# A change to a kernel

A Trainium2 kernel in raw Bass. Each change is traced through the code before it is run; then its result is given, and at the end why.

## The inputs

From the reference program:

~~~python
D_MODEL = 1024
BATCH = 1
SEQ = 512
DEPTH = 2
N_MIXERS = 2
N_LAYERS_A = (DEPTH + 1) // 2
N_LAYERS_B = DEPTH // 2
A_CHUNK = 128
A_D_FFN = 4 * D_MODEL
A_WIDTH = A_D_FFN // 2
A_GROUPS = 8
A_GROUP_DIM = A_WIDTH // A_GROUPS
B_HEAD_DIM = 64
B_HEADS = D_MODEL // (2 * B_HEAD_DIM)
B_V_DIM = 2 * B_HEAD_DIM
Q_BLOCK = 128
REL_BUCKETS = 32
REL_MAX_DISTANCE = 128
FFN_DIM = ((8 * D_MODEL // 3 + 127) // 128) * 128
CONV_WIDTH = 3
DEEPNORM_ALPHA = (2 * DEPTH) ** 0.25
DEEPNORM_BETA = (8 * DEPTH) ** -0.25
LN_EPS = 1e-5
kernel_name = "hybrid_gmlp_diffattn_convffn_deepnorm"
_drawn_inputs = setup_inputs
def setup_inputs(seed: int = 0) -> dict:
    key = jax.random.key(seed)
    ks = jax.random.split(key, 20)
    nrm = jax.random.normal
    f32 = jnp.float32
    x = nrm(ks[0], (BATCH, SEQ, D_MODEL), f32)
    positions = jnp.broadcast_to(jnp.arange(SEQ, dtype=jnp.int32)[None], (BATCH, SEQ))
    rel_bias_table = 0.5 * nrm(ks[1], (REL_BUCKETS, B_HEADS), f32)
    a_w_in = nrm(ks[2], (N_LAYERS_A, D_MODEL, A_D_FFN), f32) * D_MODEL ** -0.5
    a_norm_g = 1.0 + 0.02 * nrm(ks[3], (N_LAYERS_A, A_WIDTH), f32)
    a_norm_b = 0.02 * nrm(ks[4], (N_LAYERS_A, A_WIDTH), f32)
    a_w_s = nrm(ks[5], (N_LAYERS_A, A_GROUPS, A_CHUNK, A_CHUNK), f32) * A_CHUNK ** -0.5
    a_b_s = 1.0 + 0.1 * nrm(ks[6], (N_LAYERS_A, A_GROUPS, A_CHUNK), f32)
    a_w_out = nrm(ks[7], (N_LAYERS_A, A_WIDTH, D_MODEL), f32) * (A_WIDTH ** -0.5 * DEEPNORM_BETA)
    b_w_qkv = nrm(ks[8], (N_LAYERS_B, D_MODEL, 3 * D_MODEL), f32) * D_MODEL ** -0.5
    b_lambda = 0.1 * nrm(ks[9], (N_LAYERS_B, 4, B_HEAD_DIM), f32)
    b_subln_g = 1.0 + 0.02 * nrm(ks[10], (N_LAYERS_B, B_V_DIM), f32)
    b_w_out = nrm(ks[11], (N_LAYERS_B, B_HEADS * B_V_DIM, D_MODEL), f32) * (D_MODEL ** -0.5 * DEEPNORM_BETA)
    f_w_in = nrm(ks[12], (DEPTH, D_MODEL, 2 * FFN_DIM), f32) * D_MODEL ** -0.5
    f_conv_w = nrm(ks[13], (DEPTH, CONV_WIDTH, FFN_DIM), f32) * CONV_WIDTH ** -0.5
    f_conv_b = 0.02 * nrm(ks[14], (DEPTH, FFN_DIM), f32)
    f_w_down = nrm(ks[15], (DEPTH, FFN_DIM, D_MODEL), f32) * (FFN_DIM ** -0.5 * DEEPNORM_BETA)
    ln_g = 1.0 + 0.02 * nrm(ks[16], (DEPTH, 2, D_MODEL), f32)
    ln_b = 0.02 * nrm(ks[17], (DEPTH, 2, D_MODEL), f32)
    return {"x": x, "positions": positions, "rel_bias_table": rel_bias_table,
            "a_w_in": a_w_in, "a_norm_g": a_norm_g, "a_norm_b": a_norm_b,
            "a_w_s": a_w_s, "a_b_s": a_b_s, "a_w_out": a_w_out,
            "b_w_qkv": b_w_qkv, "b_lambda": b_lambda, "b_subln_g": b_subln_g,
            "b_w_out": b_w_out, "f_w_in": f_w_in, "f_conv_w": f_conv_w,
            "f_conv_b": f_conv_b, "f_w_down": f_w_down, "ln_g": ln_g, "ln_b": ln_b}
def setup_inputs(seed=0):
    import zlib
    import numpy as np
    out = dict(_drawn_inputs(seed))
    spreads = {}
    factors = {'a_norm_g': 32.455,
     'a_norm_b': 32.93,
     'b_lambda': 8.0,
     'b_subln_g': 22.298,
     'f_conv_b': 8.0,
     'a_b_s': 3.555}
    for name, (base, spread) in spreads.items():
        noise = np.random.default_rng([zlib.crc32(name.encode()), seed]).standard_normal(out[name].shape)
        drawn = base * np.exp(spread * noise) if base else spread * noise
        out[name] = __import__('jax').numpy.asarray(drawn.astype(out[name].dtype))
    for name, factor in factors.items():
        out[name] = (out[name] * factor).astype(out[name].dtype)
    return out
~~~

## The kernel

This version passes the check below. Parts that the changes do not touch are left out, as marked.

~~~python
import math
from contextlib import ExitStack
import concourse.bass as bass
from concourse import mybir
P = 128
NB = 512
UC = 2048
F32 = mybir.dt.float32
F32R = mybir.dt.float32r
I32 = mybir.dt.int32
ALU = mybir.AluOpType
ACT = mybir.ActivationFunctionType
# ... lines 13 to 25 left out
def encoder_kernel(nc, x, positions, rel_bias_table, a_w_in, a_norm_g, a_norm_b, a_w_s, a_b_s,
                   a_w_out, b_w_qkv, b_lambda, b_subln_g, b_w_out, f_w_in, f_conv_w, f_conv_b,
                   f_w_down, ln_g, ln_b, bounds, out):
    S, D = x.shape[1], x.shape[2]
    TB = S // P
    KD = D // P
# ... lines 32 to 34 left out
    H = rel_bias_table.shape[1]
# ... lines 36 to 42 left out
    NCP = f_conv_w.shape[1] + 1
    SPAN = 2 * S
    U_AV = 0
    U_AU = U_AV + WIDTH * KD // UC
    U_AO = U_AU + WIDTH * KD // UC
    U_F = [U_AO + MA * D // UC, 0]
    U_D = [U_F[0] + 2 * FF * KD // UC, 0]
# ... lines 50 to 53 left out
    U_V67 = U_QK1 + H - 1
    U_BO = U_V67 + 1
    U_F[1] = U_BO + D * KD // UC
    U_D[1] = U_F[1] + 2 * FF * KD // UC
# ... lines 58 to 61 left out
    KB = 1024
# ... lines 63 to 66 left out
    xt_hi = at("xt_hi", 16 * KB, [P, KD, S], F32R)
    xt_lo = at("xt_lo", 32 * KB, [P, KD, S], F32R)
# ... lines 69 to 75 left out
    R_U = 120 * KB
# ... lines 77 to 98 left out
    o_rs = at("o_rs", R_U + 66 * KB, [P, S])
# ... lines 100 to 135 left out
    ones = tiny("ones", [P, P], F32R)
# ... lines 137 to 146 left out
    eps_col = tiny("eps_col", [P, 1])
# ... lines 148 to 166 left out
    with ExitStack() as ctx:
        bank = [ctx.enter_context(nc.psum_tensor(f"bank{b}", [P, NB], F32)) for b in range(8)]
# ... lines 169 to 183 left out
        lam_step, dist_step, flag_done, tab_done = sem("lam_step"), sem("dist_step"), sem("flag_done"), sem("tab_done")
        v_mm, v_act, v_stats, v_mean, v_var, v_rstd = (sem("v_mm"), sem("v_act"), sem("v_stats"), sem("v_mean"),
                                                       sem("v_var"), sem("v_rstd"))
        v_scaled, v_gain, v_ready, vs_hi_done, vs_lo_done = (sem("v_scaled"), sem("v_gain"), sem("v_ready"),
                                                             sem("vs_hi_done"), sem("vs_lo_done"))
        y_half = sem("y_half")
        u_mm, mix_mm, u_act, y_biased, y_done = sem("u_mm"), sem("mix_mm"), sem("u_act"), sem("y_biased"), sem("y_done")
        gate_mm, up_mm, tap_mid, tap_left, tap_right, gelu_done, act_done = (
            sem("gate_mm"), sem("up_mm"), sem("tap_mid"), sem("tap_left"), sem("tap_right"), sem("gelu_done"),
            sem("act_done"))
        bv_mm, bv_hi_done, bv_lo_done = sem("bv_mm"), sem("bv_hi_done"), sem("bv_lo_done")
        q_mm, k_mm, qk_hi_done, qk_lo_done = sem("q_mm"), sem("k_mm"), sem("qk_hi_done"), sem("qk_lo_done")
        sc_mm, sc_done, exp_done = sem("sc_mm"), sem("sc_done"), sem("exp_done")
        rs_done, c1_done, p0_done, mixp_done = sem("rs_done"), sem("c1_done"), sem("p0_done"), sem("mixp_done")
        at_mm, at_hi_done, at_lo_done = sem("at_mm"), sem("at_hi_done"), sem("at_lo_done")
        pv_mm, sq_hi_done, sq_lo_done, ms_mm, ln_done, rs_o_done, o_done = (
            sem("pv_mm"), sem("sq_hi_done"), sem("sq_lo_done"), sem("ms_mm"), sem("ln_done"), sem("rs_o_done"),
            sem("o_done"))
        by_dist_stored, bias_stored, general_stored = sem("by_dist_stored"), sem("bias_stored"), sem("general_stored")
        bias_landed = [sem(f"bias_landed{t}") for t in range(TB)]
        g_step, bias_made = sem("g_step"), sem("bias_made")
# ... lines 205 to 219 stand in the diff
        def hi_of(u):
            if u in (U_BO + 2, U_BO + 3):
                h = H // 2 * (u - U_BO - 2)
                return val_hi[:, h:h + H // 2, :, :].rearrange("p h t n -> p (h t n)")
            if u + 1 in AFTER_OUT or u == U_QK0:
                return x_hi[:, :]
            if u + 2 in AFTER_OUT:
                return y_hi[:, :]
            return w_hi[:, u % 2, :]
        def lo_of(u):
            if u in (U_BO + 2, U_BO + 3):
                h = H // 2 * (u - U_BO - 2)
                return val_lo[:, h:h + H // 2, :, :].rearrange("p h t n -> p (h t n)")
            if u + 1 in AFTER_OUT or u == U_QK0:
                return x_lo[:, :]
            if u + 2 in AFTER_OUT:
                return y_lo[:, :]
            return w_lo[:, u % 2, :]
        def rows_of(u0, j):
            if u0 + j == U_BO + 3:
# ... lines 240 to 254 left out
        def _(sp):
# ... lines 256 to 260 left out
            def cols(w, c, n, k0=0, nk=KD):
# ... lines 262 to 264 left out
            def load_ln(n):
                l, j = n // 2, n % 2
                sp.wait_ge(rows_ready, TB * n) if n else sp.wait_ge(y_done, MA)
                if n == 2:
                    sp.wait_ge(sc_done, 2 * TB * H)
# ... lines 270 to 282 left out
            def load_tokens_side(w, c0, u0, n, done=0):
                for g in range(done // 2, n // 2):
                    for j in range(2):
                        u = u0 + 2 * g + j
                        load_unit(u, cols(w, c0 + NB * g, NB, KD // 2 * j, KD // 2), dst=raw(u, NB))
# ... lines 288 to 322 left out
            def load_bias(h):
                for t in range(TB):
                    if h:
                        sp.wait_ge(sc_done, 2 * TB * (h - 1) + 2 * t + 2)
# ... lines 327 to 338 left out
            load_unit(U_V67, cols(b_w_qkv[0], 2 * D + NB + 2 * P, 2 * P), dst=raw(U_V67, 2 * P))
            load_bias(H - 1)
            load_rows_of(b_w_out[0], U_BO, U_F[1] - U_BO, 2)
# ... lines 342 to 352 left out
        def landed_count(u):
            same = [v for v in range(2 + u % 2, u + 1, 2)]
            return 16 * sum(2 if v == U_QK0 or U_QK1 <= v < U_V67 else 1 for v in same)
        @block.scalar
        def _(act_e):
            def weights(u, i=None, step=0, per=16):
                more = (lambda k: i * k) if step else (lambda k: 0)
                act_e.wait_ge(w_landed[u % 2], landed_count(u) + more(per * step // 2))
                if u in (U_BO + 2, U_BO + 3):
                    act_e.wait_ge(pv_mm, H // 2 * (u - U_BO - 1))
                elif u in (U_F[0] - 2, U_F[0] - 1):
                    act_e.wait_ge(bias_made, 1)
                elif u == U_QK0:
                    act_e.wait_ge(w_used, U_BV)
                elif u in AFTER_OUT or u - 1 in AFTER_OUT:
                    act_e.wait_ge(w_used, u - 3)
                elif u >= 2 and u + 1 not in AFTER_OUT and u + 2 not in AFTER_OUT:
                    act_e.wait_ge(w_used, u - 1 + more(step))
                act_e.copy(hi_of(u), w_raw[:, u % 2, :]).then_inc(w_hi_done, 1)
# ... lines 372 to 403 left out
            def piece(p):
                u, c, n = PIECES[p]
                act_e.wait_ge(w_piece[p], 16)
                ins = act_e.copy(w_hi[:, u, c * n:c * n + n], w_raw[:, u, c * n:c * n + n])
                ins.then_inc(w_hi_done if p in (3, 5) else piece_hi, 1)
# ... lines 409 to 412 left out
            for t in range(TB):
                piece(t)
                x_half(t, 0)
            x_half(0, 1)
            piece(4)
            piece(5)
# ... lines 419 to 466 left out
            def ffn(l):
                u0, f0 = U_F[l], FB * l
                def group(i=None, first=False, last=False):
# ... lines 470 to 476 left out
                    for j in range(2):
# ... lines 478 to 480 left out
                        act_e.activation(conv[:, j, :], bank[j][:, :], ACT.Identity,
                                         bias=conv_col(l, NCP - 1, off + j), scale=conv_col(l, 1, off + j)
# ... lines 483 to 514 left out
            def query_key(h, c):
                act_e.wait_ge(q_mm if c == 0 else k_mm, h + 1)
                if h >= 2 and c == 0:
                    act_e.wait_ge(sc_mm, 2 * TB * (h - 1))
                act_e.activation(qk_hi[:, h % 2, c, :], query_key_bank(c)[:, :], ACT.Copy,
                                 scale=HD ** -0.5 if c == 0 else 1.0).then_inc(qk_hi_done, 1)
            def exps(h, t):
                for j in range(2):
                    act_e.wait_ge(sc_done, 2 * TB * h + 2 * t + j + 1)
                    act_e.activation(prob[:, t, j, :], prob[:, t, j, :], ACT.Exp, bias=nmax[:, t, j:j + 1],
                                     scale=-1.0, accum_out=psums[:, t, j:j + 1]).then_inc(exp_done, 1)
            def probs_hi(h, k):
                act_e.wait_ge(at_mm, TB * h + k + 1)
                if k == 0 and h >= 1:
                    act_e.wait_ge(pv_mm, h)
                    if h < H - 1:
                        act_e.wait_ge(ms_mm, h)
                act_e.copy(at_hi[:, k, :], bank[5 + k % 2][:, :]).then_inc(at_hi_done, 1)
            def squares(h):
                act_e.wait_ge(pv_mm, h + 1)
                if h >= 1:
                    act_e.wait_ge(ms_mm, h)
                act_e.activation(o_sq[:, :], bank[7][:, :], ACT.Square)
# ... lines 538 to 549 stand in the diff
            for n in range(TB):
                values_hi(n)
            weights(U_V45)
            query_key(0, 0)
            query_key(0, 1)
            weights(U_QK1)
            values_hi(TB)
            exps(0, 0)
            exps(0, 1)
            values_hi(TB + 1)
            weights(U_QK1 + 1)
            exps(0, 2)
            exps(0, 3)
            query_key(1, 0)
            query_key(1, 1)
            for h in range(H - 2):
                probs_hi(h, 0)
                probs_hi(h, 1)
# ... lines 568 to 580 stand in the diff
            probs_hi(h, 1)
# ... lines 582 to 588 stand in the diff
            exps(h + 1, 2)
            exps(h + 1, 3)
            values_hi(TB + 3)
            weights(U_BO + 1)
            squares(h)
            h = H - 1
# ... lines 595 to 605 stand in the diff
            stationary(o_t, None, 3, o_done, H, to=rows_of(U_BO, 3)[0])
            weights(U_F[1])
            weights(U_F[1] + 1)
            enter(3, U_F[1])
            ffn(1)
            act_e.wait_ge(tail_ready, 2)
            act_e.dma_start(out[0].rearrange("(t p) d -> t p d", p=P)[TB - 1, :, NB:D - 2 * P],
                            x_tok[:, TB - 1, NB:D - 2 * P]
                            ).then_inc(out_stored, 16)
        @block.vector
        def _(dve):
            def weights(u, dyn=0):
                dve.wait_ge(w_hi_done, u + 1 + dyn)
                if u in (U_BO + 3, U_F[0] + 2, U_F[1], U_F[1] + 2):
                    dve.wait_ge(w_lo_done, u)
                dve.tensor_tensor(lo_of(u), w_raw[:, u % 2, :], hi_of(u), ALU.subtract).then_inc(w_lo_done, 1)
            def split_rows(e, t):
                dve.wait_ge(xt_hi_done, row_count(e, t))
                for h in range(2):
                    ins = dve.tensor_tensor(xt_lo[:, 4 * h:4 * h + 4, t * P:t * P + P],
                                            bank[2 * t + h][:, :].rearrange("p (k n) -> p k n", n=P),
                                            xt_hi[:, 4 * h:4 * h + 4, t * P:t * P + P], ALU.subtract)
                ins.then_inc(xt_lo_done, 1)
            def stationary(src, n, k, i=None, step=0, to=None):
                hi, lo = (s_hi[:, k % 2, :, :], s_lo[:, k % 2, :, :]) if to is None else to
                dyn = i * step if step else 0
                dve.wait_ge(s_hi_done, n + 1 + dyn)
                dve.tensor_tensor(lo, src[:, bass.ds(i * (2 * step) + 2 * k, 2), :] if step else
                                  src[:, 2 * k:2 * k + 2, :], hi, ALU.subtract).then_inc(s_lo_done, 1)
# ... lines 635 to 704 left out
            def piece(p):
                u, c, n = PIECES[p]
                if p in (3, 5):
                    dve.wait_ge(w_hi_done, u + 1)
                else:
                    dve.wait_ge(piece_hi, p + 1 if p < 3 else 4)
                part = slice(c * n, c * n + n)
                ins = dve.tensor_tensor(w_lo[:, u, part], w_raw[:, u, part], w_hi[:, u, part], ALU.subtract)
                ins.then_inc(w_lo_done if p in (3, 5) else piece_lo, 1)
# ... lines 714 to 718 left out
            for t in range(TB):
                piece(t)
                x_half(t, 0)
            x_half(0, 1)
            piece(4)
            piece(5)
# ... lines 725 to 799 left out
            def v_lo(m, i=None):
# ... lines 801 to 803 left out
                hi, lo = gate_rows(m)
                dve.tensor_tensor(lo.rearrange("p t n -> p (t n)"), blk, hi.rearrange("p t n -> p (t n)"),
# ... lines 806 to 862 left out
            S_D[1] = S_BO + U_F[1] - U_BO
# ... lines 864 to 899 left out
            def values_lo(n):
                dve.wait_ge(bv_hi_done, n + 1)
                if n < TB:
                    dve.tensor_tensor(val_lo[:, 0:H // 2, n, :], bank[n][:, :].rearrange("p (k n) -> p k n", n=P),
                                      val_hi[:, 0:H // 2, n, :], ALU.subtract).then_inc(bv_lo_done, 1)
                else:
                    h, t = H // 2 + (n - TB) // 2 * 2, (n - TB) % 2 * 2
                    dve.tensor_tensor(val_lo[:, h:h + 2, t:t + 2, :].rearrange("p h t n -> p t h n"),
                                      pair_bank(n)[:, :].rearrange("p (t h n) -> p t h n", t=2, n=P),
                                      val_hi[:, h:h + 2, t:t + 2, :].rearrange("p h t n -> p t h n"), ALU.subtract
                                      ).then_inc(bv_lo_done, 1)
            def query_key(h, c):
                dve.wait_ge(qk_hi_done, 2 * h + c + 1)
                hi, lo = qk_hi[:, h % 2, c, :], qk_lo[:, h % 2, c, :]
                if c == 0:
                    ins = dve.scalar_tensor_tensor(out=lo, in0=query_key_bank(0)[:, :], scalar=HD ** -0.5, in1=hi,
                                                   op0=ALU.mult, op1=ALU.subtract)
                else:
                    ins = dve.tensor_tensor(lo, query_key_bank(1)[:, :], hi, ALU.subtract)
                ins.then_inc(qk_lo_done, 1)
            def scored(h, t):
# ... lines 921 to 923 left out
                for j in range(2):
                    dve.wait_ge(sc_mm, 2 * TB * h + 2 * t + j + 1)
                    dve.tensor_tensor_reduce(prob[:, t, j, :], score_bank(h, t, j)[:, :], bias_sb[:, t, :], -1.0, 3.0e38,
                                             ALU.add, ALU.min, nmax[:, t, j:j + 1]).then_inc(sc_done, 1)
# ... lines 928 to 940 left out
            def probs_lo(h, k):
                dve.wait_ge(at_hi_done, TB * h + k + 1)
                dve.tensor_tensor(at_lo[:, k, :], bank[5 + k % 2][:, :], at_hi[:, k, :], ALU.subtract
                                  ).then_inc(at_lo_done, 1)
            def values(h):
                dve.wait_ge(rs_o_done, h + 1)
                dve.scalar_tensor_tensor(out=o_t[:, h, :], in0=bank[7][:, :], scalar=sub_g[:, 0:1], in1=o_rs[:, :],
                                         op0=ALU.mult, op1=ALU.mult).then_inc(o_done, 1)
            def square_lo(h):
                dve.wait_ge(sq_hi_done, h + 1)
                hi, lo = squares_of(h)
                dve.tensor_tensor(lo[:, :], o_sq[:, :], hi[:, :], ALU.subtract).then_inc(sq_lo_done, 1)
            for n in range(TB):
                values_lo(n)
            query_key(0, 0)
            query_key(0, 1)
            values_lo(TB)
            scored(0, 0)
            scored(0, 1)
            weighed(0, 0)
            weighed(0, 1)
            values_lo(TB + 1)
            scored(0, 2)
            mixed(0, 0)
            scored(0, 3)
            mixed(0, 1)
            weighed(0, 2)
            mixed(0, 2)
            weighed(0, 3)
            mixed(0, 3)
# ... lines 971 to 982 stand in the diff
                weighed(h + 1, 1)
# ... lines 984 to 1002 stand in the diff
            weighed(h + 1, 1)
            mixed(h + 1, 0)
            stationary(o_t, S_BO, 0)
            mixed(h + 1, 1)
            weighed(h + 1, 2)
            mixed(h + 1, 2)
            weighed(h + 1, 3)
            mixed(h + 1, 3)
            values_lo(TB + 3)
            square_lo(h)
            h = H - 1
            probs_lo(h, 0)
            probs_lo(h, 1)
            stationary(o_t, S_BO + 1, 1)
            values(h - 1)
            probs_lo(h, 2)
            probs_lo(h, 3)
            square_lo(h)
            values(h)
            weights(U_BO + 3)
            stationary(o_t, S_BO + 2, 2)
            stationary(o_t, S_BO + 3, 3, to=rows_of(U_BO, 3))
# ... lines 1025 to 1042 left out
        def _(pe):
            def product(o, a_hi, a_lo, b_hi, b_lo, start, stop, frees=0):
                ins = pe.matmul(o, a_hi, b_hi, start=start, stop=False)
                if frees:
                    ins.then_inc(w_used, frees)
                pe.matmul(o, a_hi, b_lo, start=False, stop=False)
                return pe.matmul(o, a_lo, b_hi, start=False, stop=stop)
            def turn(e, t):
                pe.wait_ge(rows_ready, TB * (e - 1) + t + 1)
                for k in range(KD):
# ... lines 1053 to 1059 left out
            def blocks(o, u, m, n, t0, tn, frees=0, rows=range(KD)):
                hi = hi_of(u).rearrange("p (k n) -> p k n", n=n)
                lo = lo_of(u).rearrange("p (k n) -> p k n", n=n)
                for k in rows:
                    ins = product(o[:, t0:t0 + tn], hi[:, k, m * P:m * P + P], lo[:, k, m * P:m * P + P],
                                  xt_hi[:, k, t0:t0 + tn], xt_lo[:, k, t0:t0 + tn], k == 0, k == KD - 1,
                                  frees if k == 0 else 0)
                return ins
            def half_rows(o, u, half, t, frees=0):
                hi = w_hi[:, u % 2, :].rearrange("p (k n) -> p k n", n=NB)
                lo = w_lo[:, u % 2, :].rearrange("p (k n) -> p k n", n=NB)
                for k in range(KD // 2):
                    kk = KD // 2 * half + k
                    ins = product(o[:, :], xt_hi[:, kk, t * P:t * P + P], xt_lo[:, kk, t * P:t * P + P],
                                  hi[:, k, :], lo[:, k, :], kk == 0, kk == KD - 1, frees if k == 0 else 0)
# ... lines 1075 to 1085 left out
            def tokens_group(g, u0, done, frees, between=None):
                for half in range(2):
# ... lines 1088 to 1090 left out
                    for t in range(TB):
# ... lines 1092 to 1095 left out
                        ins = half_rows(bank[4 * (g % 2) + t], u0 + 2 * g + half, half, t,
                                        (1 if half else frees) if t == 0 else 0)
# ... lines 1098 to 1102 left out
            def out_unit(u0, j, ts, start=False, stop=False, frees=0, halves=(0, 1)):
                u = u0 + j
                hi = hi_of(u).rearrange("p (k n) -> p k n", n=D)
                lo = lo_of(u).rearrange("p (k n) -> p k n", n=D)
                rows_hi, rows_lo = rows_of(u0, j)
                for t in ts:
                    for h in halves:
                        for k in range(2):
                            c = slice(NB * h, NB * h + NB)
                            ins = product(bank[2 * t + h][:, :], rows_hi[:, k, t * P:t * P + P],
                                          rows_lo[:, k, t * P:t * P + P], hi[:, k, c], lo[:, k, c],
                                          start and k == 0, stop and k == 1, frees)
                            frees = 0
                        if stop:
                            ins.then_inc(acc_done, 1)
            def outward(u0, n, s0, e, first=1):
                held = 3 if e is None else 2
                loops = (n - 1 - held) // 2
                if loops > 1:
                    with pe.Fori(0, loops) as i:
                        for j in range(1, 3):
                            out_ready(u0, s0, j, i * 2)
                            out_unit(u0, j, range(TB), frees=1)
                for j in range(first + (2 * loops if loops > 1 else 0), n - held):
                    out_ready(u0, s0, j)
                    out_unit(u0, j, range(TB), frees=1)
                if e is None:
                    out_ready(u0, s0, n - 3)
                    out_unit(u0, n - 3, (0, 1), frees=1)
                    out_ready(u0, s0, n - 2)
                    out_unit(u0, n - 2, (0, 1))
                    out_ready(u0, s0, n - 1)
                    out_unit(u0, n - 1, (0, 1), stop=True)
                    for t in range(2, TB):
                        for h in range(2):
                            out_unit(u0, n - 3, (t,), halves=(h,))
                            out_unit(u0, n - 2, (t,), halves=(h,))
                            out_unit(u0, n - 1, (t,), stop=True, halves=(h,))
                else:
                    out_ready(u0, s0, n - 2)
                    out_unit(u0, n - 2, (0,), frees=1)
                    out_ready(u0, s0, n - 1)
                    out_unit(u0, n - 1, (0,), stop=True)
                    out_unit(u0, n - 2, (1,))
                    out_unit(u0, n - 1, (1,), stop=True)
                    out_unit(u0, n - 2, (2, 3))
                    turn(e, 0)
                    out_unit(u0, n - 1, (2,), stop=True)
                    turn(e, 1)
                    out_unit(u0, n - 1, (3,), stop=True)
# ... lines 1153 to 1185 left out
            def constant_products(n):
                for _ in range(n):
                    pe.matmul(bank[3][:, 0:P], ones[:, :], ones[:, :], start=True, stop=True)
# ... lines 1189 to 1229 left out
            def gate(k, i=None, frees=0, js=range(2)):
                dyn = 0 if i is None else i * 4
                unit_ready(U_AU + k, 0 if i is None else i * 2)
                for j in js:
# ... lines 1234 to 1238 left out
                    blocks(bank[2 * (k % 2) + j], U_AU + k, j, 2 * P, 0, S, frees if j == 0 else 0).then_inc(u_mm, 1)
            def mix(k, i=None, frees=1):
                dyn = 0 if i is None else i * 4
                for j in range(2):
# ... lines 1243 to 1246 left out
                    elif m == 0:
# ... lines 1248 to 1251 left out
                    for t in range(TB):
                        part = mix_part(j, t // 2)[:, :, t % 2 * P:t % 2 * P + P]
                        ins = pe.matmul(part, rows_hi[:, t, :], both, start=True, stop=False)
                        if frees and j == t == 0:
                            ins.then_inc(w_used, frees)
                        ins = pe.matmul(part[:, 0, :], rows_lo[:, t, :], both[:, 0, :], start=False, stop=True)
                    ins.then_inc(mix_mm, 1)
            gate(0, frees=1)
            gate(1, frees=1)
# ... lines 1261 to 1268 left out
            mix(N_AU - 2, frees=0)
# ... lines 1270 to 1274 left out
            S_D[1] = S_BO + U_F[1] - U_BO
            out_ready(U_AO, S_AO, 0)
            pe.wait_ge(u_act, MA - 2)
            out_unit(U_AO, 0, (0,), start=True)
            pe.wait_ge(u_act, MA)
            out_unit(U_AO, 0, (1,), start=True)
            pe.wait_ge(y_done, MA)
            out_unit(U_AO, 0, (2, 3), start=True)
            outward(U_AO, U_F[0] - U_AO, S_AO, 1)
            def ffn(l, e):
                u0, f0 = U_F[l], FB * l
                def first_blocks(c, j, t0, frees=0):
                    ins = blocks(bank[2 * c + j], u0 + c, j, 2 * P, t0, 2 * P, frees)
# ... lines 1288 to 1307 left out
                            if c == 0:
                                pe.wait_ge(tap_right, f0 + j + 1 + i * 2)
                            else:
                                pe.wait_ge(act_done, f0 + j + 1 + i * 2)
                            ins = blocks(bank[2 * c + j], u0 + c, j, 2 * P, 0, S, 1 if j == 0 else 0)
                            ins.then_inc(gate_mm if c == 0 else up_mm, 1)
                out_ready(U_D[l], S_D[l], 0)
                out_unit(U_D[l], 0, (2, 3), start=True, frees=1)
                pe.wait_ge(act_done, f0 + FB)
                out_unit(U_D[l], 0, (0, 1), start=True)
                if l == 0:
                    outward(U_D[0], U_BV - U_D[0], S_D[0], 2)
                else:
                    outward(U_D[1], U_END - U_D[1], S_D[1], None)
            ffn(0, 1)
            tokens_first(2, U_BV, bv_mm)
            pe.wait_ge(xt_lo_done, row_count(2, 3))
            def project(h, c, ks, frees=0):
                u = qk_unit(h)
                if ks[0] == 0:
# ... lines 1328 to 1340 stand in the diff
            def value_pair(u, t, frees=0):
                n = (TB if u == U_V45 else TB + 2) + t // 2
                if t == 0:
                    unit_ready(u)
                    if u == U_V45:
# ... lines 1346 to 1354 stand in the diff
                    ins = product(pair_bank(n)[:, t % 2 * 2 * P:t % 2 * 2 * P + 2 * P], xt_hi[:, k, t * P:t * P + P],
                                  xt_lo[:, k, t * P:t * P + P], hi[:, k, :], lo[:, k, :], k == 0, k == KD - 1,
                                  frees if k == 0 else 0)
                if t % 2:
                    ins.then_inc(bv_mm, 1)
            def scores(h, t):
                if t == 0:
                    pe.wait_ge(qk_lo_done, 2 * h + 2)
                    if h == 0:
# ... lines 1364 to 1376 stand in the diff
                            qk_hi[r, h % 2, 1, :], qk_lo[r, h % 2, 1, :], True, True).then_inc(sc_mm, 1)
            def turn_probs(h, k, frees=0):
                n = TB * h + k
                if n >= 2:
                    pe.wait_ge(at_lo_done, n - 1)
                else:
                    pe.wait_ge(bv_lo_done, TB + 2)
                for t in range(TB):
                    if k == 0:
                        pe.wait_ge(mixp_done, TB * h + t + 1)
                    ins = pe.transpose(bank[5 + k % 2][:, t * P:t * P + P], prob[:, t, 0, k * P:k * P + P],
                                       ident[:, :])
                    if k == t == 0 and frees:
                        ins.then_inc(w_used, frees)
                ins.then_inc(at_mm, 1)
            def values(h, k):
                if k == 0:
                    pe.wait_ge(bv_lo_done, TB if h < H // 2 else TB + 2 if h < H // 2 + 2 else TB + 3)
                    if h >= 1:
                        pe.wait_ge(o_done, h)
                if k == 2 and h >= H // 2 + 2:
                    pe.wait_ge(bv_lo_done, TB + 4)
                pe.wait_ge(at_lo_done, TB * h + k + 1)
                ins = product(bank[7][:, :], val_hi[:, h, k, :], val_lo[:, h, k, :], at_hi[:, k, :], at_lo[:, k, :],
                              k == 0, k == TB - 1)
                if k == TB - 1:
# ... lines 1403 to 1417 stand in the diff
                value_pair(U_V45, t, 1 if t == 0 else 0)
                value_pair(U_V45, t + 1)
                scores(0, t)
                scores(0, t + 1)
            project(1, 0, range(KD), 1)
            project(1, 1, range(KD))
            for h in range(H - 2):
                turn_probs(h, 0, 1)
                turn_probs(h, 1)
# ... lines 1427 to 1441 stand in the diff
            value_pair(U_V67, 0)
            turn_probs(h, 2)
            turn_probs(h, 3)
# ... lines 1445 to 1459 stand in the diff
            pe.wait_ge(bv_lo_done, TB + 4)
            pe.wait_ge(sc_done, 2 * TB * (H - 1) + 7)
            out_unit(U_BO, 0, (0,), start=True)
            mean_square(h - 1)
            turn_probs(h, 2)
            turn_probs(h, 3)
            out_ready(U_BO, S_BO, 1)
            out_unit(U_BO, 1, (0,))
            for k in range(TB):
                values(h, k)
            out_unit(U_BO, 1, (1,))
            mean_square(h)
            pe.wait_ge(at_lo_done, TB * H)
            out_unit(U_BO, 0, (2,), start=True, halves=(1,))
            out_unit(U_BO, 0, (3,), start=True, halves=(0,))
            out_unit(U_BO, 1, (2,), halves=(1,))
            out_unit(U_BO, 1, (3,), halves=(0,))
            pe.wait_ge(ln_done, H)
            out_unit(U_BO, 0, (2,), start=True, halves=(0,))
            pe.wait_ge(o_done, H)
            out_unit(U_BO, 0, (3,), start=True, halves=(1,))
            out_unit(U_BO, 1, (2,), frees=1, halves=(0,))
            out_unit(U_BO, 1, (3,), halves=(1,))
            outward(U_BO, U_F[1] - U_BO, S_BO, 3, first=2)
            ffn(1, 3)
        @block.gpsimd
        def _(pool):
# ... lines 1487 to 1522 left out
            pool.memset(ones[:, :].bitcast(F32), 1.0 / P).then_inc(ones_made, 1)
            pool.memset(ident[:, :], 0.0).then_inc(pool_init, 1)
            pool.memset(neg_half[:, :], -0.5).then_inc(pool_init, 1)
            pool.memset(eps_col[:, :], LN_EPS)
# ... lines 1527 to 1580 left out
            def piece(u, c):
                if c == 0:
                    pool.wait_ge(w_hi_done, u + 1)
                    pool.wait_ge(w_lo_done, u)
                part = slice(c * NB, c * NB + NB)
                ins = pool.tensor_tensor(lo_of(u)[:, part], w_raw[:, u % 2, part], hi_of(u)[:, part], ALU.subtract)
                if c == 3:
                    ins.then_inc(w_lo_done, 1)
            def weights(u):
                for c in range(4):
                    piece(u, c)
            def shares(h, t):
                pool.wait_ge(rs_done, TB * h + t + 1)
                pool.tensor_scalar(prob[:, t, 0, :], prob[:, t, 0, :], rsum[:, t, 0:1], 1.0, ALU.mult, ALU.mult
                                   ).then_inc(p0_done, 1)
            weights(U_F[0])
            weights(U_F[0] + 1)
            for t in range(TB):
                rstd(0, t)
            weights(U_BV)
            weights(U_BV + 1)
            for t in range(TB):
                rstd(1, t)
            weights(U_QK0)
            weights(U_V45)
            weights(U_QK1)
            u = U_QK1 + 1
            shares(0, 0)
            shares(0, 1)
            piece(u, 0)
            piece(u, 1)
            shares(0, 2)
            piece(u, 2)
            shares(0, 3)
# ... lines 1615 to 1631 stand in the diff
            for n in range(2, 2 * DEPTH):
                for t in range(TB):
                    rstd(n, t)
_INS = ['x', 'positions', 'rel_bias_table', 'a_w_in', 'a_norm_g', 'a_norm_b', 'a_w_s', 'a_b_s', 'a_w_out',
        'b_w_qkv', 'b_lambda', 'b_subln_g', 'b_w_out', 'f_w_in', 'f_conv_w', 'f_conv_b', 'f_w_down', 'ln_g', 'ln_b']
def kernel(**inputs):
    import numpy as _np
    import concourse.bacc as _bacc
    from concourse import mybir as _mybir
    from concourse.bass_utils import run_bass_kernel_spmd as _run
    nc = _bacc.Bacc("TRN2", target_bir_lowering=False, num_devices=1)
    arrays, args = {}, []
    given = {name: _np.ascontiguousarray(inputs[name]) for name in _INS}
    given["bucket_bounds"] = _np.array(bucket_bounds(), dtype=_np.float32)
    for name, a in given.items():
        arrays[f"in_{name}_dram"] = a
        args.append(nc.dram_tensor(f"in_{name}_dram", a.shape, _mybir.dt.from_np(a.dtype), kind="ExternalInput").ap())
    shape = given["x"].shape
    args.append(nc.dram_tensor("out_0_dram", shape, _mybir.dt.float32, kind="ExternalOutput").ap())
    encoder_kernel(nc, *args)
    r = _run(nc, [arrays], core_ids=[0])
    return r.results[0]["out_0_dram"]
~~~

## The check

Each version is built for the chip and then run in the instruction-level simulator with its race detector on. The run must end, and the outputs must be finite and agree with the reference within bounds. A version can fail by a data race, a semaphore race, a deadlock, NaN or inf, wrong values, a read of memory that it has not written, or a refusal by the build. The simulator fills memory that was never written with NaN and refuses most reads of bytes that still belong to an earlier tile.

## Change 1, to the kernel above

~~~diff
--- before.py
+++ after.py
@@ -205,15 +205,15 @@
         def qk_unit(h):
             return U_QK1 + h - 1 if h else U_QK0
         def query_key_bank(c):
-            return bank[2 * c]
+            return bank[3 * c]
         def score_bank(h, t, j):
             if h == 0:
                 return bank[(1, 4)[j] if t % 2 else 2 + j]
-            return bank[((2, 3), (1, 4), (5, 6), (2, 3))[t][j]]
+            return bank[((2, 3), (1, 4), (5, 6), (0, 2))[t][j]]
         def pair_bank(n):
             return bank[5 + n - TB if n < TB + 2 else 0]
-        def square_bank(h):
-            return bank[0 if h < H - 2 else 4]
+        def square_bank():
+            return bank[4]
         def squares_of(h):
             return (sq_hi, sq_lo) if h < H - 2 else (sz_hi, sz_lo)
         AFTER_OUT = (U_F[0], U_BV, U_F[1], U_END)
@@ -538,12 +538,13 @@
                 if h >= H - 2:
                     act_e.wait_ge(mixp_done, TB * (H - 1) + 1)
                 act_e.activation(squares_of(h)[0][:, :], bank[7][:, :], ACT.Square).then_inc(sq_hi_done, 1)
-            def root(h):
+            def log(h):
                 act_e.preload_act_table_set("natural_log")
                 act_e.wait_ge(ms_mm, h + 1)
                 if h >= 1:
                     act_e.wait_ge(o_done, h)
-                act_e.activation(o_rs[:, :], square_bank(h)[:, :], ACT.Ln, bias=eps_col[:, 0:1]).then_inc(ln_done, 1)
+                act_e.activation(o_rs[:, :], square_bank()[:, :], ACT.Ln, bias=eps_col[:, 0:1]).then_inc(ln_done, 1)
+            def root(h):
                 act_e.wait_ge(ln_done, h + 1)
                 act_e.activation(o_rs[:, :], o_rs[:, :], ACT.Exp, scale=-0.5).then_inc(rs_o_done, 1)
             weights(U_QK0)
@@ -568,13 +569,14 @@
                 weights(U_QK1 + h + 2)
                 probs_hi(h, 2)
                 probs_hi(h, 3)
-                exps(h + 1, 0)
-                exps(h + 1, 1)
-                exps(h + 1, 2)
+                if h:
+                    log(h - 1)
+                query_key(h + 2, 0)
+                if h:
+                    root(h - 1)
+                for t in range(TB):
+                    exps(h + 1, t)
                 squares(h)
-                query_key(h + 2, 0)
-                exps(h + 1, 3)
-                root(h)
                 query_key(h + 2, 1)
             h = H - 2
             probs_hi(h, 0)
@@ -582,7 +584,9 @@
             weights(U_BO)
             probs_hi(h, 2)
             probs_hi(h, 3)
+            log(h - 1)
             values_hi(TB + 2)
+            root(h - 1)
             exps(h + 1, 0)
             exps(h + 1, 1)
             stationary(o_t, None, 0, o_done, 2)
@@ -595,11 +599,13 @@
             probs_hi(h, 0)
             probs_hi(h, 1)
             stationary(o_t, None, 1, o_done, 4)
+            log(h - 1)
             root(h - 1)
             probs_hi(h, 2)
             probs_hi(h, 3)
             weights(U_BO + 2)
             squares(h)
+            log(h)
             root(h)
             weights(U_BO + 3)
             stationary(o_t, U_BO + 1, 2, o_done, 6)
@@ -971,12 +977,13 @@
             query_key(1, 0)
             for h in range(H - 2):
                 query_key(h + 1, 1)
-                probs_lo(h, 0)
-                probs_lo(h, 1)
-                probs_lo(h, 2)
-                probs_lo(h, 3)
+                for k in range(TB):
+                    probs_lo(h, k)
+                query_key(h + 2, 0)
                 scored(h + 1, 0)
                 scored(h + 1, 1)
+                if h:
+                    values(h - 1)
                 scored(h + 1, 2)
                 weighed(h + 1, 0)
                 scored(h + 1, 3)
@@ -984,19 +991,18 @@
                 mixed(h + 1, 0)
                 mixed(h + 1, 1)
                 weighed(h + 1, 2)
-                square_lo(h)
-                query_key(h + 2, 0)
                 mixed(h + 1, 2)
                 weighed(h + 1, 3)
                 mixed(h + 1, 3)
-                values(h)
+                square_lo(h)
             h = H - 2
             query_key(h + 1, 1)
             for k in range(TB):
                 probs_lo(h, k)
+            values_lo(TB + 2)
             scored(h + 1, 0)
-            values_lo(TB + 2)
             scored(h + 1, 1)
+            values(h - 1)
             scored(h + 1, 2)
             weighed(h + 1, 0)
             scored(h + 1, 3)
@@ -1328,13 +1334,13 @@
                     if c == 0:
                         unit_ready(u)
                     if h == 0:
-                        pe.wait_ge(bv_lo_done, 2 * c + 1)
+                        pe.wait_ge(bv_lo_done, 3 * c + 1)
                     elif c == 1:
-                        pe.wait_ge(sc_done, 2 * TB * (h - 1) + (5 if h == 1 else 7))
-                    elif h < 3:
+                        pe.wait_ge(sc_done, 2 * TB * (h - 1) + (6 if h == 1 else 2))
+                    else:
                         pe.wait_ge(qk_lo_done, 2 * h - 1)
-                    else:
-                        pe.wait_ge(ln_done, h - 2)
+                        if h >= 3:
+                            pe.wait_ge(sc_done, 2 * TB * (h - 1))
                 ins = blocks(query_key_bank(c), u, c, 2 * P, 0, S, frees, ks)
                 if ks[-1] == KD - 1:
                     ins.then_inc(q_mm if c == 0 else k_mm, 1)
@@ -1346,9 +1352,9 @@
                         pe.wait_ge(xt_lo_done, row_count(2, 3))
                     else:
                         pe.wait_ge(qk_lo_done, 2 * H - 1)
-                        pe.wait_ge(ln_done, H - 2)
+                        pe.wait_ge(sc_done, 2 * TB * (H - 1))
                 if t == 2 and u == U_V67:
-                    pe.wait_ge(bv_lo_done, TB + 3)
+                    pe.wait_ge(sc_done, 2 * TB * H - 1)
                 hi = w_hi[:, u % 2, :].rearrange("p (k n) -> p k n", n=2 * P)
                 lo = w_lo[:, u % 2, :].rearrange("p (k n) -> p k n", n=2 * P)
                 for k in range(KD):
@@ -1364,13 +1370,20 @@
                         pe.wait_ge(bv_lo_done, TB)
                     else:
                         pe.wait_ge(sc_done, 2 * TB * h)
+                if t == 1 and h >= 2:
+                    pe.wait_ge(ln_done, h - 1)
                 if t == 2 and h:
                     pe.wait_ge(at_lo_done, TB * h)
                 for j in range(2):
                     if h == 0 and t >= 2:
                         pe.wait_ge(sc_done, 2 * t + j - 3)
+                    elif t == 3 and j == 0:
+                        if h < H - 1:
+                            pe.wait_ge(qk_lo_done, 2 * h + 3)
+                        else:
+                            pe.wait_ge(bv_lo_done, TB + 3)
                     elif t == 3:
-                        pe.wait_ge(sc_done, 2 * TB * h + j + 1)
+                        pe.wait_ge(sc_done, 2 * TB * h + 1)
                     r = slice(HD * j, HD * j + HD)
                     q = slice(t * P, t * P + P)
                     product(score_bank(h, t, j)[:, :], qk_hi[r, h % 2, 0, q], qk_lo[r, h % 2, 0, q],
@@ -1403,15 +1416,12 @@
                     ins.then_inc(pv_mm, 1)
             def mean_square(h):
                 pe.wait_ge(sq_lo_done, h + 1)
-                if h < H - 2:
-                    pe.wait_ge(qk_lo_done, 2 * h + 5)
-                else:
-                    pe.wait_ge(sc_done, 2 * TB * H)
-                if h == H - 1:
+                pe.wait_ge(sc_done, 2 * TB * (h + 1) + 4 if h < H - 2 else 2 * TB * H)
+                if h:
                     pe.wait_ge(ln_done, h)
                 hi, lo = squares_of(h)
-                pe.matmul(square_bank(h)[:, :], ones[:, :], hi[:, :], start=True, stop=False)
-                pe.matmul(square_bank(h)[:, :], ones[:, :], lo[:, :], start=False, stop=True).then_inc(ms_mm, 1)
+                pe.matmul(square_bank()[:, :], ones[:, :], hi[:, :], start=True, stop=False)
+                pe.matmul(square_bank()[:, :], ones[:, :], lo[:, :], start=False, stop=True).then_inc(ms_mm, 1)
             project(0, 0, range(KD), 1)
             project(0, 1, range(KD))
             for t in range(0, TB, 2):
@@ -1427,15 +1437,14 @@
                 project(h + 2, 0, range(0, 3))
                 turn_probs(h, 2)
                 turn_probs(h, 3)
-                project(h + 2, 0, range(3, 6))
+                project(h + 2, 0, range(3, KD))
                 for t in range(TB):
                     scores(h + 1, t)
+                project(h + 2, 1, range(0, 3))
                 for k in range(TB):
                     values(h, k)
-                project(h + 2, 0, range(6, KD))
-                project(h + 2, 1, range(0, 4))
+                project(h + 2, 1, range(3, KD))
                 mean_square(h)
-                project(h + 2, 1, range(4, KD))
             h = H - 2
             turn_probs(h, 0, 1)
             turn_probs(h, 1)
@@ -1445,15 +1454,13 @@
             value_pair(U_V67, 1)
             for t in range(TB):
                 scores(h + 1, t)
+            for k in range(TB):
+                values(h, k)
             value_pair(U_V67, 2)
-            values(h, 0)
-            values(h, 1)
             value_pair(U_V67, 3)
             out_ready(U_BO, S_BO, 0)
             pe.wait_ge(sc_done, 2 * TB * H)
             out_unit(U_BO, 0, (1,), start=True, frees=1)
-            values(h, 2)
-            values(h, 3)
             h = H - 1
             turn_probs(h, 0)
             turn_probs(h, 1)
@@ -1615,17 +1622,9 @@
             piece(u, 3)
             for h in range(1, H):
                 u = U_QK1 + h + 1
-                piece(u, 0)
-                piece(u, 1)
-                shares(h, 0)
-                piece(u, 2)
-                shares(h, 1)
-                if h == H - 1:
-                    piece(u, 3)
-                shares(h, 2)
-                if h < H - 1:
-                    piece(u, 3)
-                shares(h, 3)
+                weights(u)
+                for t in range(TB):
+                    shares(h, t)
             weights(U_BO + 1)
             weights(U_BO + 2)
             weights(U_F[1] + 1)
~~~

### Trace

**Step 1. The hunks in order.**
- Helpers: keys move from bank 2 to bank 3. Score tile t=3 (h≥1) moves from banks (2,3) to (0,2). The mean square is always in bank 4.
- ACT: `root` is split into `log` (`ms_mm`, `o_done`, `ln_done`, `o_rs`) and `root` (`rs_o_done`).
- ACT loop: `log(h-1)`, `query_key(h+2, 0)`, `root(h-1)`, then the exps, `squares(h)`, `query_key(h+2, 1)`. Heads 6 and 7 gain separate log and root calls.
- DVE loop: `query_key(h+2, 0)` comes before `scored`, `values(h-1)` is delayed by one head, and `square_lo(h)` is last. For head 6, `values_lo(TB + 2)` comes before `scored`.
- PE `project`, `value_pair`, `scores`, `mean_square`: new waits on `bv_lo_done`, `sc_done`, `qk_lo_done`, `ln_done`.
- PE loop: `project` is split as 0–2 and 3–7 for both c. For head 6, all four `values(h, k)` come before `value_pair(U_V67, 2)` and `value_pair(U_V67, 3)`.
- Pool: whole `weights(u)`, then four `shares(h, t)`.

Constants: H = 1024/128 = 8, TB = 4, KD = 8.

**Step 2. Head 0 start, banks 0 and 3.** `project(0, 1)` writes bank 3 after `bv_lo_done` ≥ 3·1+1 = 4, which is `values_lo(3)`, the reader of bank 3. `scores(0, 0)` overwrites bank 3 after `qk_lo_done` ≥ 2, the key's last reader. `project(1, 1)` waits for `sc_done` ≥ 6, and the sixth score read is (t=2, j=1), bank 3. The indices match.

**Step 3. Does bank 0 now collide between queries and score tile 3?** `scores(1, 3)`, j=0, waits for `qk_lo_done` ≥ 5. DVE's order is (0,0), (0,1), (1,0), (1,1), (2,0), so 5 is the query of head 2, the last one written to bank 0. In the other direction, `project(3, 0)` waits for `sc_done` ≥ 16, and the bank 0 score read is number 15. For j=1, bank 2 is freed by `sc_done` ≥ 9, the read of (1, 0, 0). Both directions are ordered.

**Step 4. Bank 3 in the middle.** `project(2, 1, range(0, 3))` follows `scores(1, t)` and waits for `sc_done` ≥ 8+2 = 10, the read of (1, 0, 1) from bank 3. Its accumulation is interrupted only by `values(h, k)` in bank 7, so no foreign `start=True` clears its bits. `scores(2, 0)` needs `qk_lo_done` ≥ 6, the key of head 2. This bank closes too.

**Step 5. Bank 4 shared by score (t=1, j=1) and the mean square.** `mean_square(0)` waits for `sc_done` ≥ 12, the read of (1, 1, 1). `scores(2, 1)` waits for `ln_done` ≥ 1, which is `log(0)`. `mean_square(1)` waits for `sc_done` ≥ 20 and `ln_done` ≥ 1. For h=5 the numbers are 52 and 5. Every handover has a wait.

**Step 6. Could the delayed log, root and values form a cycle in the loop?** At h=1, ACT `log(0)` needs `ms_mm` 1, issued at the end of PE trip 0. `query_key(3, 0)` needs `q_mm` 4, which PE gives before `scores(2, t)`, and `sc_mm` ≥ 16, from trip 0. `root(0)` gives `rs_o_done` 1. DVE `values(0)` follows `scored(2, 1)` and gives `o_done` 1, which PE `values(1, 0)` requires. `scores(2, 3)` needs `qk_lo_done` 7, and DVE `query_key(3, 0)` precedes `scored(2, 0)`. There is no cycle. `log(1)` waits for `o_done` 1 before overwriting `o_rs`. The addresses sharing bytes with `o_rs` are left out, so no alias claim is possible.

**Step 7. `square_lo` and `squares`.** ACT `squares(h)` waits for `pv_mm` h+1, then DVE `square_lo(h)` feeds `mean_square(h)`. PE issues the last part of `project(h+2, 1)` before that wait, so `k_mm` can rise for ACT. Trips 0 to 5 complete.

**Step 8. Pool.** `weights(u)` with u = U_QK1+h+1 waits for `w_hi_done` u+1, produced by ACT in trip h-1. At h=7 u is U_BO, and ACT's `weights(U_BO)` stands in head 6 and asks for `w_used` ≥ U_BO-1 = U_QK1+7, given by `turn_probs(6, 0, 1)`. Moving the shares after the whole split costs time only.

**Step 9. Head 6 on PE, up to the scores.** `value_pair(U_V67, 0)` writes bank 0 after `qk_lo_done` ≥ 15 and `sc_done` ≥ 56. `value_pair(U_V67, 1)` raises `bv_mm` to 4+2+1 = 7. ACT runs `log(5)`, `values_hi(TB + 2)`, `root(5)`, and DVE's `values_lo(TB + 2)` raises `bv_lo_done` to 7. `scores(7, 3)`, j=0, waits for `bv_lo_done` ≥ TB+3 = 7, which is met.

**Step 10. Head 6 values: who supplies the second half of V67?** PE now issues `for k in range(TB): values(h, k)` with h = 6. At k=0, the `TB + 3` branch needs 7, met, and `o_done` ≥ 6 comes from DVE `values(5)`. k=1 passes. At k=2 the unchanged line applies: `if k == 2 and h >= H // 2 + 2: pe.wait_ge(bv_lo_done, TB + 4)`. Since 6 ≥ 6, the target is 8.

The only increments of `bv_lo_done` are in DVE's `values_lo`: n = 0..7, one each. The eighth is `values_lo(TB + 3)`, which covers `val[6:8, t=2:4]` and begins with `dve.wait_ge(bv_hi_done, n + 1)`, that is 8. Its source is `pair_bank(7)`, bank 0, filled by `value_pair(U_V67, 2)` and `value_pair(U_V67, 3)`. Those two calls now stand after the `values` loop on the same PE queue.

The body of ACT's `values_hi` is left out, but its input is that `bv_mm` product, whose eighth increment comes from `value_pair(U_V67, 3)`. The old order had `values(h, 0)`, `values(h, 1)`, then `value_pair(U_V67, 3)`, and `values(h, 2)` only later, so the same wait could be met.

**Step 11. Can anything else release it?** PE is blocked in its own stream at `values(6, 2)`. DVE finishes head 7's scores and mixing, since all eight score products were issued earlier, then stops at `values_lo(TB + 3)`. ACT reaches `values_hi(TB + 3)` and has only `bv_mm` 7 behind it. The cycle is PE wait → DVE `bv_lo_done` 8 → ACT `bv_hi_done` 8 → PE `bv_mm` 8.

**Step 12. Places after it.** `value_pair(U_V67, 2)` waits for `sc_done` ≥ 63, protecting bank 0 from the read of (7, 3, 0). `mean_square(6)` waits for 64 and `ln_done` 6. Neither is reached.

**Step 13. Weighing.** The bank moves in steps 2 to 5 each have a matching wait, and no earlier race shows in the printed lines. The stall at `values(6, 2)` holds on every schedule, because producer and waiter share one in-order queue in the wrong order. The forecast is a deadlock in head 6.

Verdict before the run: it deadlocks (chance of passing: 3 in 100).

### Result

The version deadlocked.

~~~text
DeadlockException: Deadlock detected!
simulate(): machine quiescent with 16 timeline(s) still parked — deadlock:
  core 0 I-1295: parked on SemWait { wait: SyncWait { sync_type: semaphore, id: 174, ant_name: Some("bv_mm"), wait_mode: sem_ge_imm, wait_value: Some(8), wait_reg: None }, receive_overhead_ns: 8 }
  core 0 I-2840: parked on SemWait { wait: SyncWait { sync_type: semaphore, id: 175, ant_name: Some("bv_hi_done"), wait_mode: sem_ge_imm, wait_value: Some(8), wait_reg: None }, receive_overhead_ns: 7 }
  core 0 I-402: parked on SemWait { wait: SyncWait { sync_type: semaphore, id: 111, ant_name: Some("w_lo_done"), wait_mode: sem_ge_imm, wait_value: Some(71), wait_reg: None }, receive_overhead_ns: 0 }
[cut]
~~~

## Trying a fix

Step 10 already found this fault: the PE waits at `values(6, 2)` for `bv_lo_done` 8. The message shows two of its consequences, `bv_mm` parked at 8 and `bv_hi_done` parked at 8. `value_pair(U_V67, 3)` must precede `values(h, 2)`; the message is cut.

~~~diff
--- before.py
+++ after.py
@@ -1455,6 +1455,6 @@
             for t in range(TB):
                 scores(h + 1, t)
-            for k in range(TB):
-                values(h, k)
+            values(h, 0)
+            values(h, 1)
             value_pair(U_V67, 2)
             value_pair(U_V67, 3)
@@ -1462,4 +1462,6 @@
             pe.wait_ge(sc_done, 2 * TB * H)
             out_unit(U_BO, 0, (1,), start=True, frees=1)
+            values(h, 2)
+            values(h, 3)
             h = H - 1
             turn_probs(h, 0)
~~~

Both value pairs now stand before the wait for `bv_lo_done` 8. `value_pair(U_V67, 2)` needs only `sc_done` 63, from products already issued, so `bv_mm` can reach 8. `squares(6)` still finds `pv_mm` 7 later, and no count changes. The output product uses banks 2 and 3, away from the open sum in bank 7. The remaining risk is a race in head 7 or over left-out addresses, which the deadlock may have hidden; a pass is more likely. Chance of passing: 80 in 100.

The patched version passed the check.

The run confirms that the eighth `bv_mm` can now be given and that the simulator finds no race left; the patched version was not run on a chip. The patch cures the fault. It gives up the unbroken `values` loop of head 6: `values(h, 2)` and `values(h, 3)` stand behind the output product again. The wait needs them only behind `value_pair(U_V67, 3)`, a placement that no run tested.

## Why change 1 failed

The rule comes from the code: on one in-order queue, a wait must not stand ahead of the only call that can start the chain it waits for. The wait for `bv_lo_done` 8 hides behind `if k == 2 and h >= H // 2 + 2:`, so it binds only in the late heads.

Before the change, `value_pair(U_V67, 3)` stood ahead of `values(h, 2)`, and that order alone protected the wait. A chip would hang as well (not run); the Trainium skill's page "Debugging Trainium Hangs" names unsatisfiable semaphore waits as a cause.

The trace in hindsight. The forecast was right, and steps 10 and 11 decided it. The recounted values hold: `sc_done` 6, 10, 12, 15, 16, 20, 52, 63, `qk_lo_done` 5, 7, 15, and `bv_mm` 7 after `value_pair(U_V67, 1)`. Steps 9 to 11 relied on the left-out body of `values_hi` and on the four first `bv_mm` increments in `tokens_first`; the results agree with both. Step 6 left open which bytes share an address with `o_rs`. The failing run did not settle that; the patched version keeps the delayed logs and roots and the bank moves of steps 2 to 5, and the simulator reports no race in it.

To carry over. When consumer calls are moved ahead of producer calls on the same in-order engine queue, evaluate each wait inside them, conditional ones included, for that trip, and follow the awaited count through the other engines to see whether its source now stands behind the wait.
